# A change to a kernel

A Trainium2 kernel in raw Bass. Each change is traced through the code before it is run; then its result is given, and at the end why.

## The inputs

From the reference program:

~~~python
D_MODEL = 1024
BATCH = 1
SEQ = 512
DEPTH = 1
DEC_BATCH = 8
DEC_SEQ = 16
PAST_LEN = 1024
CHUNK = 64
GM_CHUNK = 128
GM_HEADS = 8
GM_HEAD_DIM = 128
GM_WIDTH = GM_HEADS * GM_HEAD_DIM
SSD_HEADS = 16
SSD_HEAD_DIM = 64
SSD_WIDTH = SSD_HEADS * SSD_HEAD_DIM
SSD_GROUPS = 2
SSD_STATE = 128
CONV_W = 4
CONV_DIM = SSD_WIDTH + 2 * SSD_GROUPS * SSD_STATE
D_MIX = GM_WIDTH + SSD_WIDTH
D_IN_PROJ = 2 * GM_WIDTH + SSD_WIDTH + CONV_DIM + SSD_HEADS
D_FF = 2816
N_MOD = 9
EPS = 1e-6
kernel_name = "hymba_gmlp_ssd_macaron_adaln_stream"
_drawn_inputs = setup_inputs
def setup_inputs(seed: int = 0) -> dict:
    key = jax.random.key(seed)
    ks = jax.random.split(key, 25)
    f32 = jnp.float32
    def nrm(k, shape, s):
        return jax.random.normal(k, shape, f32) * s
    dt0 = jnp.exp(jax.random.uniform(ks[17], (DEPTH, SSD_HEADS), f32, math.log(1e-3), math.log(1e-1)))
    return {
        "x_prompt": nrm(ks[0], (BATCH, SEQ, D_MODEL), 1.0),
        "x_sample": nrm(ks[1], (DEC_BATCH, DEC_SEQ, D_MODEL), 1.0),
        "state_ssm": nrm(ks[2], (DEPTH, DEC_BATCH, SSD_HEADS, SSD_HEAD_DIM, SSD_STATE), 0.1),
        "state_conv": nrm(ks[3], (DEPTH, DEC_BATCH, CONV_W - 1, CONV_DIM), 0.5),
        "c_prompt": nrm(ks[4], (BATCH, D_MODEL), 1.0),
        "c_sample": nrm(ks[5], (DEC_BATCH, D_MODEL), 1.0),
        "w_ada": nrm(ks[6], (DEPTH, D_MODEL, N_MOD * D_MODEL), 0.5 * D_MODEL ** -0.5),
        "b_ada": nrm(ks[7], (DEPTH, N_MOD * D_MODEL), 0.02),
        "norm_g": 1.0 + nrm(ks[8], (DEPTH, 3, D_MODEL), 0.02),
        "ffn_w1": nrm(ks[9], (DEPTH, 2, D_MODEL, 2 * D_FF), D_MODEL ** -0.5),
        "ffn_w2": nrm(ks[10], (DEPTH, 2, D_FF, D_MODEL), D_FF ** -0.5),
        "w_in": nrm(ks[11], (DEPTH, D_MODEL, D_IN_PROJ), D_MODEL ** -0.5),
        "gm_norm_g": 1.0 + nrm(ks[12], (DEPTH, GM_WIDTH), 0.02),
        "gm_ws": nrm(ks[13], (DEPTH, GM_HEADS, GM_CHUNK, GM_CHUNK), GM_CHUNK ** -0.5),
        "gm_b": 1.0 + nrm(ks[14], (DEPTH, GM_HEADS, GM_CHUNK), 0.02),
        "conv_w": nrm(ks[15], (DEPTH, CONV_W, CONV_DIM), CONV_W ** -0.5),
        "conv_b": nrm(ks[16], (DEPTH, CONV_DIM), 0.02),
        "dt_bias": dt0 + jnp.log(-jnp.expm1(-dt0)),
        "a_log": jnp.log(jax.random.uniform(ks[18], (DEPTH, SSD_HEADS), f32, 1.0, 16.0)),
        "d_skip": 1.0 + nrm(ks[19], (DEPTH, SSD_HEADS), 0.1),
        "ssd_norm_g": 1.0 + nrm(ks[20], (DEPTH, SSD_WIDTH), 0.02),
        "w_out": nrm(ks[21], (DEPTH, D_MIX, D_MODEL), D_MIX ** -0.5),
        "final_norm_g": 1.0 + nrm(ks[22], (D_MODEL,), 0.02),
        "w_ada_final": nrm(ks[23], (D_MODEL, 2 * D_MODEL), 0.5 * D_MODEL ** -0.5),
        "b_ada_final": nrm(ks[24], (2 * D_MODEL,), 0.02),
    }
def setup_inputs(seed=0):
    import zlib
    import numpy as np
    out = dict(_drawn_inputs(seed))
    spreads = {}
    factors = {'gm_norm_g': 8.398,
     'gm_b': 46.035,
     'd_skip': 5.295,
     'ssd_norm_g': 32.939,
     'final_norm_g': 2.875,
     'b_ada_final': 2.833}
    for name, (base, spread) in spreads.items():
        noise = np.random.default_rng([zlib.crc32(name.encode()), seed]).standard_normal(out[name].shape)
        drawn = base * np.exp(spread * noise) if base else spread * noise
        out[name] = __import__('jax').numpy.asarray(drawn.astype(out[name].dtype))
    for name, factor in factors.items():
        out[name] = (out[name] * factor).astype(out[name].dtype)
    return out
~~~

## The kernel

This version passes the check below. Parts that the changes do not touch are left out, as marked.

~~~python
from contextlib import ExitStack
import concourse.bass as bass
from concourse import mybir
F32 = mybir.dt.float32
F32R = mybir.dt.float32r
ACT = mybir.ActivationFunctionType
ALU = mybir.AluOpType
AX = mybir.AxisListType
P = 128
D_MODEL = 1024
SEQ = 512
DEC_BATCH = 8
# ... lines 13 to 18 left out
KD = D_MODEL // P
# ... lines 20 to 26 left out
KQ = KD // 2
WB = KQ * P
# ... lines 29 to 71 left out
DUO_GAP = (12, 14)
def trunk_program(nc, x_prompt, x_sample, state_ssm, state_conv, c_prompt, c_sample, w_ada, b_ada, norm_g,
# ... lines 74 to 100 left out
    after = sb("after", [P, 2, P])
# ... lines 102 to 109 left out
    eps_t = sb("eps_t", [P, 1])
    rcol = sb("rcol", [P, TT])
    warm = sb("warm", [P, 1])
# ... lines 113 to 124 left out
    hidf = sb("hidf", [P, 2 * KQ * TOK], stack=plain)
    hnf = sb("hnf", [P, KQ * 3 * TOK], stack=plain)
    plain.close()
    hid_hi = sb("hid_hi", [P, KQ * TOK], F32R, reg)
    hid_lo = sb("hid_lo", [P, KQ * TOK], F32R, reg)
    tT = sb("tT", [P, KQ * 3 * TOK], F32R, reg)
# ... lines 131 to 196 left out
    sb("below_y", [P, 2 * KQ * TOK], stack=reg)
# ... lines 198 to 218 left out
    d_mm, d_row, d_tr, d_sum = sem("d_mm"), sem("d_row"), sem("d_tr"), sem("d_sum")
# ... lines 220 to 230 left out
    hnf_ready, t_sum, thi_ready, t_ready = sem("hnf_ready"), sem("t_sum"), sem("thi_ready"), sem("t_ready")
# ... lines 232 to 321 left out
    def hn_f(f):
        kk, odd = f % KQ, f // KQ
        return hnf[:, kk * 3 * TOK + odd * TOK:kk * 3 * TOK + (odd + 1) * TOK]
# ... lines 325 to 327 left out
    def t1_f(kk):
        o = (kk // 2 * KQ + KQ - 1) * TOK + kk % 2 * HALF
        return hidf[:, o:o + HALF]
    def t1_two(q):
        return hidf[:, (q * KQ + KQ - 1) * TOK:(q * KQ + KQ) * TOK].rearrange("p (k x) -> p k x", k=2)
# ... lines 333 to 343 left out
    b11, t1, b21, b22 = quarter(0, 0), quarter(0, 1), quarter(KQ, 0), quarter(KQ, 1)
# ... lines 345 to 362 left out
    for part, kh in enumerate(PARTS):
# ... lines 364 to 369 left out
        JOB_END += [BLK_DOWN[-1] + KQ, BLK_DOWN[-1] + KD]
# ... lines 371 to 381 left out
    def job_of(b):
        kind, p, j = BLOCK[b]
        return JOB_PAIR[p] if kind != "down" else JOB_DOWN[p] + j // KQ
# ... lines 385 to 395 left out
    def source_of(fi, b):
        kind, p, j = BLOCK[b]
        w = raw[raw_of(fi, job_of(b))]
        if kind == "down":
            c = j % KQ
# ... lines 401 to 414 left out
    def third_beside(fi, part):
        return fi == 1 and PARTS[part] == KQ - 1
# ... lines 417 to 423 left out
    def lane_of(duo):
        return int(duo in (DUO_GAP[0] + 1, DUO_GAP[1] + 1))
    def duo_raw(duo, j):
        return gap_raw[int(duo > DUO_GAP[1])][j] if lane_of(duo) else sraw[j][:, :]
    def duo_in(duo, j):
        if lane_of(duo):
            return g_in[j], 16 * (FIRST_RAW.count(2 + j) + 1 + int(duo > DUO_GAP[1]))
        return s_in[j], 16 * (FIRST_RAW.count(j) + duo + 1 - int(duo > DUO_GAP[0]) - int(duo > DUO_GAP[1]))
# ... lines 432 to 472 left out
    def _(sp):
# ... lines 474 to 482 left out
        def load_duo(duo, js=range(2)):
            m = ADA_FIRST + 2 * duo
            src, c = (wada, m) if m < ADA_MAIN else (wadaf, m - ADA_MAIN)
            if duo == DUO_GAP[0] + 1:
                sp.wait_ge(blk_done, BLK_DOWN[-1])
            elif not lane_of(duo):
                wait(sp, d_mm, duo)
# ... lines 490 to 506 left out
        def load_first_weights(odd):
            for d in range(2):
                c = 2 * d + odd
                sp.dma_start(kxn(raw[raw_of(0, 0)][:, c * WB:(c + 1) * WB], KQ, P),
                             w1[0][:, odd * KQ:(odd + 1) * KQ, d * D_FF:d * D_FF + P]).then_inc(first_in[odd], 16)
# ... lines 512 to 553 left out
        load_duo(DUO_GAP[0] + 1)
# ... lines 555 to 591 left out
        for i in range(KD // 2):
# ... lines 593 to 598 left out
            if i:
                load_duo(DUO_GAP[1] + int(i == 3), ((0,), (1,), range(2))[i - 1])
        sp.wait_ge(wlo_done, U_END)
        load_job(1, 1)
        load_ffn(1, 2, {2: DUO_GAP[1] + 2, JOB_PAIR[5] + 2: DUO_GAP[1] + 3})
# ... lines 604 to 611 left out
    def _(pool):
# ... lines 613 to 633 left out
        nc.gpsimd.memset(eps_t[:, :], EPS).then_inc(masks_done, 1)
        def first_product(j):
            f = FIRST_TILE[j]
            st.done(nc.gpsimd.tensor_tensor(out=hn_f(f)[:, SEQ:TOK], in0=xT[:, f * TOK + SEQ:(f + 1) * TOK],
                                            in1=rT[:, SEQ:TOK], op=ALU.mult))
        def norm_samples(m, used0, shift, scale):
# ... lines 640 to 649 left out
            for j in range(KD):
                f = FIRST_TILE[j] if m == 0 else j if used0 else j // 2 + KQ * (j % 2)
                t = tms[f % 2][:, :] if used0 else hn_f(f)[:, SEQ:TOK]
# ... lines 653 to 724 left out
    def _(pe):
# ... lines 726 to 848 left out
        def duo_rows(duo):
# ... lines 850 to 855 left out
            for kk in range(KQ):
                for j in range(2):
                    for kh in range(2):
                        k, q = kh * KQ + kk, 2 * j + kh
                        last = mm(q_rows[lane_of(duo)][q * QUAD:(q + 1) * QUAD, :], c_f32[:, k, :],
                                  kxn(duo_raw(duo, j), KD, ADA_COLS)[:, k, :], start=(kk == 0), stop=(kk == KQ - 1))
            last.then_inc(d_mm, 1)
# ... lines 863 to 877 left out
        def plain_first(fi):
            g = fi * NB
            order = [j // 2 + KQ * (j % 2) for j in range(KD)] if fi else FIRST_TILE
            rows, cols = (FIRST_ROWS, FIRST_COLS) if fi == 0 else ({}, {})
            for j, k in enumerate(order):
                odd, kk = divmod(k, KQ)
# ... lines 884 to 906 left out
        def plain_pair(fi, p):
            b = BLK_PAIR[p]
            for d in range(2):
                for odd in range(2):
# ... lines 911 to 915 left out
                    for kk in range(KQ):
                        k = odd * KQ + kk
# ... lines 918 to 923 left out
        def product(fi, b, out, block, first, groups=None):
            pe.wait_ge(blk_lo, fi * NB + b + 1)
            whi_, wlo_ = (slot_of(fi, b, lo, WB) for lo in range(2))
            for kk in range(KQ):
# ... lines 928 to 930 left out
                for t, (w, a) in enumerate(((whi_, a_hi), (whi_, a_lo), (wlo_, a_hi))):
                    last = mm(out, w[:, kk * P:(kk + 1) * P], a, start=(first and kk == 0 and t == 0),
                              stop=(kk == KQ - 1 and t == 2), skip_group_check=not first)
            last.then_inc(blk_done, 1)
        def wino_pair(fi, p, cols):
# ... lines 936 to 940 left out
            if p == PLAIN:
# ... lines 942 to 949 left out
                pe.wait_ge(t_ready, 6 * fi + KQ + 2)
# ... lines 951 to 970 left out
        def first_downs(fi, part):
            b, kt, third = fi * NB + BLK_DOWN[part], PARTS[part], third_beside(fi, part)
            other = kt - 1 if kt == KQ - 1 else kt - 2
# ... lines 974 to 1044 left out
        def ffn(fi):
            cols = None
            for part, kh in enumerate(PARTS):
                for p in range(PART0[part], PART0[part] + kh):
# ... lines 1049 to 1059 left out
                    if fi == 1 and p == 0:
                        duo_cols(DUO_GAP[1])
                        duo_cols(DUO_GAP[1] + 1)
# ... lines 1063 to 1076 left out
        pe.wait_ge(d_sum, DUO_GAP[0])
# ... lines 1078 to 1081 left out
        for q in range(2):
            duo_rows(DUO_GAP[0] + q)
# ... lines 1084 to 1086 left out
        for q in range(2):
            duo_cols(DUO_GAP[0] + q)
# ... lines 1089 to 1096 left out
        pe.wait_ge(d_sum, DUO_GAP[0] + 2)
# ... lines 1098 to 1321 left out
        for q in range(2):
            duo_rows(DUO_GAP[1] + q)
# ... lines 1324 to 1332 left out
    def _(act):
        st = Steps(act, act_step)
        A = nc.scalar.activation
# ... lines 1336 to 1342 left out
            if not isinstance(i, int) or n + 2 * i not in (U_X + 2, U_OG + 2):
                wait(act, unit_done, i * 2 + (n - 1))
            A(weights(n, i, 0, w), wraw[p][:, 0:w], ACT.Copy).then_inc(whi_done, 1)
        def done(n, i=0):
            act.wait_ge(unit_done, i * 2 + (n + 1))
        def blk(fi, b):
            if b >= NB:
                return
            kind, p, j = BLOCK[b]
            if kind == "wino" and j in S_AT:
                act.wait_ge(s_sum, 4 * wino_before(fi, p) + (FIRST_S_AT if p == PLAIN else S_AT)[j])
            elif fi == 0 and kind == "plain" and p == 0:
                act.wait_ge(first_in[j // 2], 32)
            else:
                act.wait_ge(raw_in[raw_of(fi, job_of(b))], raw_count(fi, job_of(b)))
            if b >= SLOTS:
                act.wait_ge(blk_done, fi * NB + b - SLOTS + 1)
            elif fi:
                act.wait_ge(unit_done, U_OY if b < 3 else U_END)
            A(slot_as(fi, b, 0), source_of(fi, b), ACT.Copy).then_inc(blk_hi, 1)
        def rms_root(m):
            act.wait_ge(rms_mm, m)
            A(rcol[:, :], pC[:, 0:TOK].rearrange("p (c x) -> p c x", x=P)[:, :, 0], ACT.Sqrt, bias=eps_t[:, 0:1]
              ).then_inc(rms_sqrt, 1)
        def copy_r(m):
            src = pC if m else acc[0]
            act.wait_ge(r_tr, 2 * m + 1)
            A(rT[:, SEQ:TOK], src[:, SEQ:TOK], ACT.Copy).then_inc(rs_ready, 1)
            act.wait_ge(r_tr, 2 * m + 2)
            A(rT[:, 0:SEQ], src[:, 0:SEQ], ACT.Copy).then_inc(rinv_ready, 1)
        def sqrt_table():
            A(warm[:, :], eps_t[:, :], ACT.Sqrt)
        def z_prompt(f):
            wait(act, z_tr, f - 1)
            A(tmp[f % 2][:, 0:SEQ], xT[:, f * TOK:f * TOK + SEQ], ACT.Copy, scale=modc[:, 10 * KD + f, 0:1]
              ).then_inc(prod_ready, 1)
        def z_row(f):
            act.wait_ge(z_tr, f + 1)
            A(y_row[:, :, f * P:(f + 1) * P], z_bank_of(f)[:, 0:TOK].rearrange("p (c n) -> p c n", c=TT), ACT.Copy
              ).then_inc(z_rowed, 1)
        def last_square(m, ready):
            act.wait_ge(xhalf_ready, LAST_SQUARE[m] + 1)
            A(half_of(sq, 0), half_of(tile(xT, KD - 1), 0), ACT.Square).then_inc(sqhalf_ready, 1)
            act.wait_ge(x_ready, ready)
            A(half_of(sq, 1), half_of(tile(xT, KD - 1), 1), ACT.Square).then_inc(sq_ready, 1)
        def norm(m, hn0, shift):
            for f in range(KD):
                b = modc[:, shift + f, 0:1]
                act.wait_ge(prod_ready, prod0[0] + f + 1)
                act.wait_ge(tms_ready, tms0[0] + f + 1)
                A(tile(hn_hi, f), tmp[f % 2][:, :], ACT.Identity, bias=b).then_inc(nhi_ready, 1)
            prod0[0] += KD
            tms0[0] += KD
        prod0, tms0 = [0], [0]
        def shifted(fi, order, j, shift):
            t, k = hn_f(order[j])[:, 0:SEQ], shift + order[j]
            act.wait_ge(prod_ready, prod0[0] + j + 1)
            if fi == 0:
                act.wait_ge(mod_ready, j // 2 + 1)
            A(t, t, ACT.Identity, bias=modc[:, k, 0:1], scale=modc[:, KD + k, 0:1]).then_inc(hnf_ready, 1)
        def high(fi, order, j):
            act.wait_ge(hnf_ready, fi * KD + j + 1)
            act.wait_ge(tms_ready, tms0[0] + j + 1)
            A(tile(hn_hi, order[j]), hn_f(order[j]), ACT.Copy).then_inc(nhi_ready, 1)
        def norm_first():
            def row(s):
                act.wait_ge(ch_mm, s + 1)
                wait(act, ch_tr, s - 1)
                A(ada_row[s % 2][:, :], ch_rows[s % 2], ACT.Copy).then_inc(ch_row, 1)
            row(0)
            row(1)
            blk(0, 0)
            blk(0, 1)
            shifted(0, FIRST_TILE, 0, 0)
            high(0, FIRST_TILE, 0)
            shifted(0, FIRST_TILE, 1, 0)
            high(0, FIRST_TILE, 1)
            row(2)
            row(3)
            for j in range(2, KD, 2):
# ... lines 1423 to 1428 stand in the diff
                if j + 2 < KD:
                    row(j + 2)
# ... lines 1431 to 1437 stand in the diff
            order = [j // 2 + KQ * (j % 2) for j in range(KD)]
            shifted(1, order, 0, shift)
            high(1, order, 0)
            shifted(1, order, 1, shift)
            for j in range(1, KD):
                if j + 1 < KD:
                    shifted(1, order, j + 1, shift)
                high(1, order, j)
            A(warm[:, :], eps_t[:, :], ACT.Silu)
            prod0[0] += KD
            tms0[0] += KD
        act.dma_start(b_row[0:N_MOD * KD, :], b_ada[0].rearrange("(r c) -> r c", c=P)).then_inc(setup_in, 16)
        act.dma_start(b_row[N_MOD * KD:MODT, :], b_ada_final.rearrange("(r c) -> r c", c=P)).then_inc(setup_in, 16)
        for r, src in ((R_NORM, norm_g[0].rearrange("a (r c) -> (a r) c", c=P)),
                       (R_FINAL, final_norm_g.rearrange("(r c) -> r c", c=P)),
                       (R_SSDN, ssd_norm_g[0].rearrange("(r c) -> r c", c=P)),
                       (R_CW, conv_w[0].rearrange("a (r c) -> (a r) c", c=P)),
                       (R_CB, conv_b[0].rearrange("(r c) -> r c", c=P))):
            act.dma_start(p_row[r:r + src.shape[0], :], src).then_inc(setup_in, 16)
        act.wait_ge(pool_step, 2)
        A(warm[:, :], ident[:, 0:1], ACT.Silu)
        for c in range(TT):
            act.wait_ge(x_in[c], 16)
            A(hn_lo[:, 0:D_MODEL], x_row[c][:, :], ACT.Square, accum_out=rcol[:, c:c + 1]).then_inc(tok_sq, 1)
            act.wait_ge(tok_sq, c + 1)
            if c == 1:
                act.wait_ge(c_in, 32)
                A(c_sil[:, :], c_row[:, :], ACT.Silu).then_inc(c_silu, 1)
        act.wait_ge(masks_done, 1)
        A(rcol[:, :], rcol[:, :], ACT.Sqrt, bias=eps_t[:, 0:1], scale=1.0 / D_MODEL).then_inc(rms_sqrt, 1)
        act.wait_ge(c_tr, 1)
        c_cols = pB[:, 0:KD * NSTR].rearrange("p (k c) -> p k c", c=NSTR)
        A(c_f32[:, :, 0:NSTR], c_cols, ACT.Copy).then_inc(c_used, 1)
        copy_r(0)
        def duo_row(duo):
            lane = lane_of(duo)
            act.wait_ge(d_mm, duo + 1 + int(duo in DUO_GAP))
            if not lane:
                wait(act, d_tr, duo)
            A(srow[:, lane * ADA_COLS:(lane + 1) * ADA_COLS], q_rows[lane], ACT.Copy).then_inc(d_row, 1)
        def t_high(fi, kk):
            act.wait_ge(t_sum, 3 * (KQ * fi + kk + 1))
            A(t_part(0, kk, 0, 1), t2_f(kk), ACT.Copy)
            A(t_part(0, kk, 1, 3), t34_f(kk)[:, :], ACT.Copy).then_inc(thi_ready, 1)
        def t1_high(fi):
            act.wait_ge(blk_done, fi * NB + BLK_PAIR[PLAIN])
            for q in range(2):
                A(hn_hi[:, 2 * q * TOK:2 * (q + 1) * TOK].rearrange("p (k x) -> p k x", k=2)[:, :, HALF:TOK],
                  t1_two(q), ACT.Copy).then_inc(thi_ready, 1)
        def hid_high(fi, p):
            act.wait_ge(hidp_done, fi * N_PAIR + p + 1)
            A(tile(hid_hi, p - PART0[PART_OF[p]]), hidp[:, :], ACT.Copy).then_inc(hhi_ready, 1)
        def plain_pair(fi, p):
            b = BLK_PAIR[p]
            act.wait_ge(blk_done, fi * NB + b + 2)
            A(split2(silg[:, :]), halves(acc[0]), ACT.Silu).then_inc(silu_done, 1)
            if p == 0:
                blk(fi, 5)
                blk(fi, 6)
            if p == 0:
                t_high(fi, 0)
                blk(fi, b + 7)
                t_high(fi, 1)
                hid_high(fi, p)
                blk(fi, b + 8)
                return
            t_high(fi, 2)
            blk(fi, b + 5)
            t_high(fi, 3)
            blk(fi, b + 6)
            t1_high(fi)
        def wino_pair(fi, p):
            b, n = BLK_PAIR[p], wino_before(fi, p)
            x = x_bank[p % 2]
            def snapshot(name, bank, done):
                act.wait_ge(blk_done, fi * NB + b + done)
                A(snaps[name], bank, ACT.Copy).then_inc(snap, 1)
            if p != PLAIN + 1:
                snapshot("s0", x, 1)
            if p == PLAIN:
# ... lines 1518 to 1555 left out
            A(silg[:, 0:HALF], c11, ACT.Silu)
            act.wait_ge(blk_done, fi * NB + b + 7)
            A(silg[:, HALF:TOK], x, ACT.Silu).then_inc(silu_done, 1)
# ... lines 1559 to 1604 left out
        for q in range(2):
            duo_row(DUO_GAP[0] + q)
# ... lines 1607 to 1625 left out
        def xbc_out(n, i, j):
# ... lines 1627 to 1633 left out
            A(dst[:, 0:SEQ], cacc[:, 0:SEQ], ACT.Silu)
            A(by_stream(dst[:, SEQ:TOK]), by_stream(cacc[:, PAD_P:PAD], PAD_S)[:, :, 0:DEC_SEQ],
              ACT.Silu).then_inc(xcv_ready, 1)
# ... lines 1637 to 1697 left out
        def silu_z(j):
            n = U_Z + j
            done(n)
            A(split2(tile(zs, j)), halves(acc[n % 2]), ACT.Silu).then_inc(acc_free[n % 2], 1)
# ... lines 1702 to 1730 left out
        def v_stats(h):
# ... lines 1732 to 1734 left out
            A(stat[:, 3, :], stat[:, 2, :], ACT.Sqrt, bias=eps_t[:, 0:1], scale=1.0 / P).then_inc(vstd_ready, 1)
# ... lines 1736 to 1796 left out
        for q in range(2):
            duo_row(DUO_GAP[1] + q)
# ... lines 1799 to 1804 left out
    def _(dve):
# ... lines 1806 to 1851 left out
        def first_sum(fi, b):
            w = raw[raw_of(fi, job_of(b))]
            dve.wait_ge(raw_in[raw_of(fi, job_of(b))], raw_count(fi, job_of(b)))
            if wino_before(fi, BLOCK[b][1]):
                dve.wait_ge(blk_lo, last_low[4])
            s_add(s1w[:, :], w[:, 2 * WB:3 * WB], w[:, 3 * WB:4 * WB], ALU.add)
        def second_sum(fi, b):
            w = raw[raw_of(fi, job_of(b))]
            dve.wait_ge(s_sum, 4 * wino_before(fi, BLOCK[b][1]) + 1)
            s_add(w[:, 2 * WB:3 * WB], w[:, 0:WB], w[:, 2 * WB:3 * WB], ALU.subtract)
        def third_sum(fi, b):
            n = wino_before(fi, BLOCK[b][1])
            if n:
                dve.wait_ge(blk_lo, last_low[2])
            dve.wait_ge(s_sum, 4 * n + (1 if BLOCK[b][1] == PLAIN else 2))
            s_add(s2w[:, :], s1w[:, :], raw[raw_of(fi, job_of(b))][:, 0:WB], ALU.subtract)
        def first_sums(fi, b):
            if b not in BLOCK or BLOCK[b][0] != "wino" or BLOCK[b][2] or BLOCK[b][1] == PLAIN or (fi, b) in summed:
                return
            summed.add((fi, b))
            first_sum(fi, b)
            second_sum(fi, b)
        summed, last_low = set(), {}
        def blk(fi, b):
            if b >= NB:
                return
            kind, p, j = BLOCK[b]
            w = raw[raw_of(fi, job_of(b))]
            if kind == "wino":
                n = wino_before(fi, p)
                first_sums(fi, b)
                if j == 1 and p > PLAIN:
                    third_sum(fi, b)
                if j == 3:
                    dve.wait_ge(s_sum, 4 * n + 3)
                    dve.wait_ge(blk_lo, fi * NB + b - 2)
                    s_add(w[:, 0:WB], w[:, WB:2 * WB], s2w[:, :], ALU.subtract)
            dve.wait_ge(blk_hi, fi * NB + b + 1)
            V.tensor_tensor(out=slot_as(fi, b, 1), in0=source_of(fi, b), in1=slot_as(fi, b, 0).bitcast(F32),
                            op=ALU.subtract).then_inc(blk_lo, 1)
            if kind == "wino":
                last_low[j] = fi * NB + b + 1
        def add_square(k, square=sq):
            dve.wait_ge(sq_ready, k + 1)
            V.tensor_tensor(out=ssum[:, :], in0=ssum[:, :], in1=square[:, :], op=ALU.add).then_inc(sq_added, 1)
        def r_of(m):
            dve.wait_ge(rms_sqrt, m + 1)
            V.reciprocal(out=rcol[:, :], in_=rcol[:, :]).then_inc(rcol_ready, 1)
        def times_r(f, n=TOK):
            V.tensor_tensor(out=hn_f(f)[:, 0:n], in0=xT[:, f * TOK:f * TOK + n], in1=rT[:, 0:n], op=ALU.mult
                            ).then_inc(prod_ready, 1)
        def low(j, f):
            dve.wait_ge(nhi_ready, nhi0[0] + j + 1)
            V.tensor_tensor(out=tile(hn_lo, f), in0=hn_f(f), in1=tile(hn_hi, f).bitcast(F32), op=ALU.subtract
                            ).then_inc(hn_ready, 1)
        def first_samples(j):
            f = FIRST_TILE[j]
            tv = by_stream(hn_f(f)[:, SEQ:TOK])
            scale, shift = (modc[:, q + f, 1:NSTR].unsqueeze(2).broadcast_to([P, DEC_BATCH, DEC_SEQ]) for q in (KD, 0))
            dve.wait_ge(prod_ready, j + 1)
            st.done(V.tensor_tensor(out=tv, in0=tv, in1=scale, op=ALU.mult))
            wait(dve, tms_ready, j)
            V.tensor_tensor(out=tv, in0=tv, in1=shift, op=ALU.add).then_inc(tms_ready, 1)
        def norm_first():
            dve.wait_ge(rinv_ready, 1)
            for j in range(KQ):
                times_r(FIRST_TILE[j], SEQ if j % 2 else TOK)
            first_scale(0)
            first_samples(0)
            blk(0, 0)
            blk(0, 1)
            low(0, FIRST_TILE[0])
            low(1, FIRST_TILE[1])
            for j in range(KQ, KD):
                times_r(FIRST_TILE[j], SEQ if j % 2 else TOK)
            for j in range(2, KD, 2):
                first_scale(j // 2)
                first_samples(j)
                if j == KQ:
                    blk(0, 2)
# ... lines 1932 to 1937 stand in the diff
            order = [j // 2 + KQ * (j % 2) for j in range(KD)]
            dve.wait_ge(rinv_ready, m + 1)
            times_r(order[0], SEQ)
            times_r(order[1])
# ... lines 1942 to 1948 stand in the diff
            def prod(f):
                V.scalar_tensor_tensor(out=tmp[f % 2][:, 0:SEQ], in0=xT[:, f * TOK:f * TOK + SEQ],
                                       scalar=modc[:, scale + f, 0:1], in1=rT[:, 0:SEQ],
                                       op0=ALU.mult, op1=ALU.mult).then_inc(prod_ready, 1)
            prod(0)
            for f in range(KD):
                if f == 1:
                    dve.wait_ge(ssum_zero, (1, 2, 0, 3)[m])
                if f + 1 < KD:
                    if f >= 1:
                        dve.wait_ge(hn_ready, nhi0[0] + f)
                    prod(f + 1)
                dve.wait_ge(nhi_ready, nhi0[0] + f + 1)
                V.scalar_tensor_tensor(out=tile(hn_lo, f), in0=tmp[f % 2][:, :], scalar=modc[:, shift + f, 0:1],
                                       in1=tile(hn_hi, f).bitcast(F32), op0=ALU.add, op1=ALU.subtract
                                       ).then_inc(hn_ready, 1)
            nhi0[0] += KD
        nhi0 = [0]
        dve.wait_ge(masks_done, 1)
        V.tensor_reduce(out=quadsum[:, :], in_=ident[:, :].rearrange("p (q c) -> p c q", c=QUAD),
                        axis=AX.X, op=ALU.add).then_inc(quads_done, 1)
        for c in range(TT):
            dve.wait_ge(xt_tr, c + 1)
            V.tensor_copy(xT[:, :].rearrange("p (f t) -> p f t", t=TOK)[:, :, c * P:(c + 1) * P],
                          acc[c % 2][:, :].rearrange("p (f t) -> p f t", t=P)).then_inc(xt_done, 1)
        r_of(0)
        dve.wait_ge(par_tr, 1)
        V.tensor_copy(b_col[:, :], pB[:, BANK:BANK + MODT])
        V.tensor_copy(par[:, :], pB[:, BANK + P:BANK + P + N_PAR]).then_inc(quads_done, 1)
        dve.wait_ge(quads_done, 2)
        def duo_sum(duo):
            dve.wait_ge(d_tr, duo + 1 + int(duo in DUO_GAP))
            base = 2 * ADA_FIRST + 4 * duo
            out = modc[:, base:base + 4, :].rearrange("p (j t) c -> p j t c", t=2)
            part = q_cols[lane_of(duo)].rearrange("p (t j h c) -> p h j t c", t=2, j=2, c=QUAD)[:, :, :, :, 0:NSTR]
            bias = b_col[:, base:base + 4].rearrange("p (j t) -> p j t", t=2).unsqueeze(3)
            st.done(V.tensor_tensor(out=out, in0=part[:, 0], in1=bias.broadcast_to([P, 2, 2, NSTR]), op=ALU.add))
            V.tensor_tensor(out=out, in0=part[:, 1], in1=out, op=ALU.add).then_inc(d_sum, 1)
        def first_scale(q):
            for s in (2 * q, 2 * q + 1):
                dve.wait_ge(ch_tr, s + 1)
                m = 2 * FIRST_CHUNK[s]
                V.tensor_tensor(out=modc[:, m:m + 2, :], in0=ch_cols[s % 2].rearrange("p (f c) -> p f c", c=NSTR),
                                in1=b_col[:, m:m + 2].unsqueeze(2).broadcast_to([P, 2, NSTR]), op=ALU.add
                                ).then_inc(ch_sum, 1)
            dve.wait_ge(ch_sum, 2 * q + 2)
            g = par[:, R_NORM + m - KD:R_NORM + m - KD + 2].unsqueeze(2).broadcast_to([P, 2, NSTR])
            v = modc[:, m:m + 2, :]
            V.scalar_tensor_tensor(out=v, in0=v, scalar=1.0, in1=g, op0=ALU.add, op1=ALU.mult).then_inc(mod_ready, 1)
            dve.wait_ge(mod_ready, q + 1)
        def norm_scale(row, scale):
            g = par[:, row:row + KD].unsqueeze(2).broadcast_to([P, KD, NSTR])
            v = modc[:, scale:scale + KD, :]
            return V.scalar_tensor_tensor(out=v, in0=v, scalar=1.0, in1=g, op0=ALU.add, op1=ALU.mult)
        def spread_gate(q, factor):
            v = modc[:, (3 * q + 2) * KD:(3 * q + 3) * KD, :]
            g = gate[:, q, :].rearrange("p (f g) -> p f g", f=KD)
            V.tensor_scalar(out=g[:, :, 0:GRP - DEC_BATCH],
                            in0=v[:, :, 0:1].broadcast_to([P, KD, GRP - DEC_BATCH]),
# ... lines 2008 to 2024 stand in the diff
                            op=ALU.subtract)
            V.tensor_tensor(out=t_part(1, kk, 1, 3), in0=t34_f(kk)[:, :], in1=t_part(0, kk, 1, 3).bitcast(F32),
                            op=ALU.subtract).then_inc(t_ready, 1)
        def t1_low(fi):
            for q in range(2):
                dve.wait_ge(thi_ready, 6 * fi + KQ + q + 1)
                dst, high = (t[:, 2 * q * TOK:2 * (q + 1) * TOK].rearrange("p (k x) -> p k x", k=2)[:, :, HALF:TOK]
                             for t in (hn_lo, hn_hi))
                V.tensor_tensor(out=dst, in0=t1_two(q), in1=high.bitcast(F32), op=ALU.subtract).then_inc(t_ready, 1)
        def hid_low(fi, p):
            dve.wait_ge(hhi_ready, fi * N_PAIR + p + 1)
            i = p - PART0[PART_OF[p]]
            V.tensor_tensor(out=tile(hid_lo, i), in0=hidp[:, :], in1=tile(hid_hi, i).bitcast(F32), op=ALU.subtract
                            ).then_inc(hid_ready, 1)
        def gated_pair(fi, p):
            dve.wait_ge(blk_done, fi * NB + BLK_PAIR[p] + 4)
            dve.wait_ge(silu_done, fi * N_PAIR + p + 1)
            V.tensor_tensor(out=split2(hidp[:, :]), in0=split2(silg[:, :]), in1=halves(acc[1]), op=ALU.mult
                            ).then_inc(hidp_done, 1)
# ... lines 2044 to 2050 stand in the diff
                gated_pair(fi, p)
                t_low(fi, 0)
                blk(fi, b + 7)
                t_low(fi, 1)
                hid_low(fi, p)
                blk(fi, b + 8)
                return
            first_sum(fi, b + 4)
            t_sums(fi, 2)
            third_sum(fi, b + 4)
            t_sums(fi, 3)
            t_low(fi, 2)
            blk(fi, b + 5)
            t_low(fi, 3)
            blk(fi, b + 6)
            second_sum(fi, b + 4)
            t1_low(fi)
            blk(fi, b + 7)
        def first_c11(fi, p):
            n = wino_before(fi, p)
            dve.wait_ge(blk_done, fi * NB + BLK_PAIR[p] + 2)
            dve.wait_ge(snap, 4 * n + 1)
            dve.wait_ge(hidp_done, fi * N_PAIR + p)
            V.tensor_tensor(out=c11, in0=snaps["s0"], in1=w_bank, op=ALU.add).then_inc(c_sum, 1)
        def wino_pair(fi, p, cols):
            b, n = BLK_PAIR[p], wino_before(fi, p)
            if p == PLAIN:
                blk(fi, b + 4)
                gated_pair(fi, p - 1)
                blk(fi, b + 5)
                first_c11(fi, p)
                hid_low(fi, p - 1)
                blk(fi, b + 6)
                if cols is not None:
                    duo_sum(cols)
                blk(fi, b + 7)
                dve.wait_ge(blk_done, fi * NB + b + 6)
            else:
                blk(fi, b + 7)
                blk(fi, b + 8)
                if cols is not None:
                    duo_sum(cols)
                blk(fi, b + 9)
                dve.wait_ge(blk_done, fi * NB + b + 4)
                dve.wait_ge(snap, 4 * n + 3)
            dve.wait_ge(hid_ready, fi * N_PAIR + p)
            V.tensor_tensor(out=c21, in0=snaps["s1"], in1=z_bank, op=ALU.add).then_inc(c_sum, 1)
            if p == PLAIN:
                blk(fi, b + 8)
                blk(fi, b + 9)
            blk(fi, b + 10)
            dve.wait_ge(snap, 4 * n + 4)
            V.tensor_tensor(out=c22, in0=snaps["s2"], in1=snaps["p7"], op=ALU.add).then_inc(c_sum, 1)
            blk(fi, b + 11)
            if p > PLAIN:
                dve.wait_ge(blk_done, fi * NB + b + 6)
                dve.wait_ge(hidp_done, fi * N_PAIR + p)
                V.tensor_tensor(out=c11, in0=snaps["s0"], in1=w_bank, op=ALU.add).then_inc(c_sum, 1)
            blk(fi, b + 12)
            first_sums(fi, b + 14)
            dve.wait_ge(silu_done, fi * N_PAIR + p + 1)
            dve.wait_ge(c_sum, 3 * n + 2 + int(p == PLAIN))
            V.tensor_tensor(out=hidp[:, :], in0=silg[:, :], in1=hidp[:, :], op=ALU.mult).then_inc(hidp_done, 1)
            blk(fi, b + 13)
            hid_low(fi, p)
        def down(fi, part, d, q, between):
            b, last = fi * NB + BLK_DOWN[part] + d, part == len(PARTS) - 1
            used = (down_used, (fi * len(PARTS) + part) * KD + d + 1)
            a = down_halves(fi, part, d)
            if last:
                wait(dve, x_ready, 2 * KD * fi + d)
            if last and d == KD - 1:
                add_gated_by_halves((1, 4)[fi], a, q, (blk_done, b + 1), used, between)
                return
            dve.wait_ge(blk_done, b + 1)
            x = tile(xT, d)
            gated_samples(a, q, d)
            gated_prompt(x, a, q, d, 0, HALF)
            gated_prompt(x, a, q, d, HALF, SEQ).then_inc(down_used, 1)
            dve.wait_ge(*used)
# ... lines 2131 to 2135 left out
        def ffn(fi, q, sq0):
            cols = None
            for part, kh in enumerate(PARTS):
                for p in range(PART0[part], PART0[part] + kh):
# ... lines 2140 to 2143 left out
                    if fi == 1 and p == 0:
                        duo_sum(DUO_GAP[1])
                        duo_sum(DUO_GAP[1] + 1)
# ... lines 2147 to 2155 left out
                for d in range(KD):
# ... lines 2157 to 2174 left out
                    if part == len(PARTS) - 1 and d == 2 and fi == 0:
                        dve.wait_ge(d_sum, DUO_GAP[0])
# ... lines 2177 to 2225 left out
        for q in range(2):
            duo_sum(DUO_GAP[0] + q)
        xbc(U_X + 1, 0, 1)
        dve.wait_ge(d_sum, DUO_GAP[0] + 2)
# ... lines 2230 to 2525 left out
~~~

## The check

Each version is built for the chip and then run in the instruction-level simulator with its race detector on. The run must end, and the outputs must be finite and agree with the reference within bounds. A version can fail by a data race, a semaphore race, a deadlock, NaN or inf, wrong values, a read of memory that it has not written, or a refusal by the build. The simulator fills memory that was never written with NaN and refuses most reads of bytes that still belong to an earlier tile. The race detector takes semaphore waits and drains, with what follows from them, as order. Queue order serves between TensorE's matmuls and transposes, except in the row-tile case below; on another engine it does not order a compute instruction's write after an earlier compute instruction's read, whatever the distance. It also counts as data races, when nothing orders them, two engines on one PSUM bank and 32-partition quadrant, reads included; two matmuls from different row tiles of one tiling mode into one bank and quadrant; and two Pool instructions in which different Q7 cores both read or both write the same 16 partitions, the cores being counted from each operand's start partition. A wait on an engine's compute instruction covers its earlier compute instructions. Most reads of SBUF or PSUM bytes last written under another tensor's name are refused, padding included.

## Change 1, to the kernel above

~~~diff
--- before.py
+++ after.py
@@ -1423,6 +1423,8 @@
                 if j == KQ:
                     blk(0, 2)
                     blk(0, 3)
+                if j == KD - 2:
+                    A(warm[:, :], eps_t[:, :], ACT.Silu)
                 shifted(0, FIRST_TILE, j, 0)
                 high(0, FIRST_TILE, j)
                 shifted(0, FIRST_TILE, j + 1, 0)
@@ -1431,7 +1433,6 @@
                 high(0, FIRST_TILE, j + 1)
                 if j + 2 < KD:
                     row(j + 3)
-            A(warm[:, :], eps_t[:, :], ACT.Silu)
             prod0[0] += KD
             tms0[0] += KD
         def norm_ffn(shift):
@@ -1932,6 +1933,8 @@
                 low(j, FIRST_TILE[j])
                 if j == KQ:
                     blk(0, 3)
+                if j == KD - 2:
+                    t_sums_one(0, 0)
                 low(j + 1, FIRST_TILE[j + 1])
             nhi0[0] += KD
         def norm_ffn(m):
@@ -1942,7 +1945,11 @@
             for j, f in enumerate(order):
                 if j + 2 < KD:
                     times_r(order[j + 2])
+                if j == KD - 2:
+                    dve.wait_ge(d_mm, DUO_GAP[1] + 2)
+                    t_sums_one(1, 0)
                 low(j, f)
+            t_sums_three(1, 0)
             nhi0[0] += KD
         def norm(m, shift, scale):
             dve.wait_ge(rinv_ready, m + 1)
@@ -2008,17 +2015,22 @@
                             scalar1=factor, scalar2=None, op0=ALU.mult)
             st.done(V.tensor_scalar(out=g[:, :, GRP - DEC_BATCH:GRP], in0=v[:, :, 1:NSTR],
                                     scalar1=factor, scalar2=None, op0=ALU.mult))
-        def t_sums(fi, kk):
-            a, b, n = hn_f(kk), hn_f(kk + KQ), 3 * (KQ * fi + kk)
+        def t_sums_one(fi, kk):
+            a = hn_f(kk)
             if kk >= 2:
                 dve.wait_ge(t_ready, 6 * fi + kk - 1)
             V.tensor_tensor(out=t1_f(kk), in0=half_of(a, 1), in1=half_of(a, 0), op=ALU.subtract).then_inc(t_sum, 1)
+        def t_sums_three(fi, kk):
+            a, b, n = hn_f(kk), hn_f(kk + KQ), 3 * (KQ * fi + kk)
             V.tensor_tensor(out=half_of(t34_f(kk), 0), in0=half_of(b, 1), in1=half_of(a, 1), op=ALU.subtract)
             dve.wait_ge(t_sum, n + 1)
             V.tensor_tensor(out=t2_f(kk), in0=half_of(b, 1), in1=t1_f(kk), op=ALU.subtract).then_inc(t_sum, 1)
             dve.wait_ge(t_sum, n + 2)
             V.tensor_tensor(out=half_of(t34_f(kk), 1), in0=half_of(b, 0), in1=t2_f(kk), op=ALU.subtract
                             ).then_inc(t_sum, 1)
+        def t_sums(fi, kk):
+            t_sums_one(fi, kk)
+            t_sums_three(fi, kk)
         def t_low(fi, kk):
             dve.wait_ge(thi_ready, 6 * fi + kk + 1)
             V.tensor_tensor(out=t_part(1, kk, 0, 1), in0=t2_f(kk), in1=t_part(0, kk, 0, 1).bitcast(F32),
@@ -2044,7 +2056,8 @@
         def plain_pair(fi, p):
             b = BLK_PAIR[p]
             if p == 0:
-                t_sums(fi, 0)
+                if fi == 0:
+                    t_sums_three(0, 0)
                 blk(fi, 5)
                 blk(fi, 6)
                 t_sums(fi, 1)
~~~

### Trace

1. The hunks in order.
- ACT `norm_first`: the dummy `A(warm[:, :], eps_t[:, :], ACT.Silu)` moves from after the loop to j == KD - 2 = 6. It touches `warm` and `eps_t`.
- DVE `norm_first`: `t_sums_one(0, 0)` is added between `low(6)` and `low(7)`. It touches `hnf`, `hidf` and `t_sum`.
- DVE `norm_ffn`: at j = 6 a wait on `d_mm` and `t_sums_one(1, 0)` are added, and `t_sums_three(1, 0)` follows the loop.
- `t_sums` is split into `t_sums_one` (t1) and `t_sums_three` (t34 half 0, t2, t34 half 1).
- DVE `plain_pair`: `t_sums(fi, 0)` becomes `t_sums_three(0, 0)` for fi = 0 only.

2. Does the moved Silu change a value or race? `warm` receives a throwaway result, and no printed line reads it. The following ACT calls in the loop are Identity and Copy, which the Trainium skill lists as fillers of every table set, so a Silu set serves them. `eps_t` is ordered by `act.wait_ge(masks_done, 1)` before the first Sqrt. The previous printed write of `warm`, the Silu on `ident`, is followed by `act.wait_ge(tok_sq, c + 1)` on ACT's own later increment, and that wait covers the earlier instruction. Closed.

3. Is every count of `t_sum` still right? For fi = 0, kk = 0, n = 0: t1 brings it to 1, `dve.wait_ge(t_sum, n + 1)` asks 1, t2 brings 2, and the last sum brings 3. For kk = 1, n = 3 gives 4, 5, 6. After kk = 3 the value is 12. For fi = 1, kk = 0, n = 12: t1 in `norm_ffn` gives 13, and the three-part function waits 13 and 14 and ends at 15. ACT `t_high(1, 0)` waits 3 * (4 + 0 + 1) = 15. `plain_pair(1, 0)` skips both parts, then calls `t_sums(1, 1)` with n = 15. No sum is made twice or omitted, and all increments stay on DVE in the old relative order. Closed.

4. Are the inputs of t1 ready in `norm_first`? It reads both halves of `hn_f(0)`, 640 columns (TOK, from 512 prompt and 128 sample tokens). The prompt columns come from `shifted` on ACT (`hnf_ready`); the samples come from DVE or Pool (`tms_ready`). `high` waits on both before it increments `nhi_ready`, and `low(6, ...)` waits `nhi_ready` >= 7, covering the first seven entries of `FIRST_TILE`. That list is left out. Could tile 0 be its last entry? `first_scale(q)` handles two adjacent modulation tiles, `modc[:, m:m + 2, :]` with m even, so tile 0 starts a pair and belongs to the even position of it, provided the list follows the chunk order that `shifted` consumes through `mod_ready, j // 2 + 1`. Even positions are at most 6, so seven entries cover it.

5. Is the destination free at that time? `t1_f(0)` is `hidf[:, 3 * TOK:3 * TOK + HALF]`, columns 1920 to 2239. Early users of those bytes could be input staging or the first modulation weights; the allocation is partly left out. At j = 6 DVE has run `first_scale(3)`, which waits `ch_tr` >= 8. The eighth transpose follows `row(7)`, which waited `ch_mm` >= 8, so every product of the first chunks has read its weights. The xT copies by DVE waited for all `xt_tr`. ACT's first write to `hid_hi` is `hid_high`, after `hidp_done`, in the pair. Between t1 and its reader t2 stand `low(7)`, whatever lines precede `plain_pair`, and the t34 half 0 sum; `low` writes `hn_lo`. The value survives under the name `hidf`.

6. Does t1 damage something that `low` or `high` still needs? It only reads `hnf` and writes `hidf`. `low(7)` reads another tile of `hnf` and its `hn_hi`. Reads against reads on SBUF by ACT and DVE are no race. Closed by the operands.

7. `norm_ffn`, fi = 1. `order` is 0, 4, 1, 5, 2, 6, 3, 7. At j = 6 `low` has run for j = 0 to 5, so `nhi_ready` covers tiles 0 and 4 in full. t1 reads tile 0; the three sums read tiles 0 and 4. Every input is finished, with samples included, since `high` waits `tms_ready` too. The last `times_r` is issued at j = 5 for order[7], tile 7, so it rewrites neither input.

8. What protected the destinations in fi = 1 before? DVE's `blk(1, 4)` stood before the pair and waited on the `blk_hi` of ACT's `blk(1, 4)`, which follows the row copies and their `d_mm` 16; that implies the rows' products were complete. Now the sums run ahead of it. The new line `dve.wait_ge(d_mm, DUO_GAP[1] + 2)` asks 16. ACT's `duo_row(14)` asks 14 + 1 + 1 = 16 and `duo_row(15)` asks 16, so 16 is exactly the completion of both duos, the last readers of `gap_raw[1]`. A matmul's read of raw weights in the reused region is therefore ordered. What of the transposes that `d_tr` counts? They read the row buffer `srow` and write `q_cols`; the sums write `hidf`, `t34_f` and `t2_f`. The definitions of the latter two are left out, so an overlap cannot be shown; a name overlap with `srow` has no printed support.

9. Can the `d_mm` wait hang? PE issues `duo_rows(14)` and `duo_rows(15)` at its tail, and the matching `duo_cols` are inside `ffn(1)`, which needs their rows, so the rows precede `ffn(1)`. SP loads duo 14 after `wait(sp, d_mm, 14)`, a product of earlier duos, and duo 15 in the i == 3 pass; neither printed line needs a `norm_ffn` result. The waits inside `duo_rows` are partly left out. DVE's `duo_sum(14)` comes after `norm_ffn`, but it frees columns, which `duo_rows` writes nowhere: it writes `q_rows`. Earlier d_sum waits stop at `DUO_GAP[0] + 2` = 14. No cycle is seen.

10. Old contents of the t34 buffer and of the hid tile in fi = 1? For t34, fi = 0 reads ended with `t_low`, which waited on ACT's `thi_ready`. Later mixer users finished before `rinv_ready` m + 1: that normalisation needs the final x, and DVE forms x after the last output units. The t34 second half waits t_sum n + 2 before reading t2. The `t_ready` wait applies only to kk >= 2 and is unchanged; for kk = 2 it asks 6 * fi + 1, supplied by `t_low(fi, 0)` in the pair as before.

11. Operand legality: the subtractions are the same SBUF instructions with the same shapes, and no PSUM bank is touched by the moved sums. `t_sums_one` and `t_sums_three` are defined after `norm_first` in the text, but Python resolves them when the call runs, as it already does with `first_scale`.

12. Weighing: the riskiest new access is the write of `t1_f(0)` and the following t34 and t2 writes in fi = 1, ahead of `blk(1, 4)`; `dve.wait_ge(d_mm, DUO_GAP[1] + 2)` closes it for the weights in the gap. The fi = 0 write is closed by `ch_tr` 8 in `first_scale(3)`. What remains is unseen aliasing of `t34_f` and `t2_f`. The forecast is that the version passes.

Verdict before the run: it passes the check (chance of passing: 86 in 100).

### Result

The version passed the check. It also gave the right result on a Trainium2 chip.

## Why change 1 passed

A near version failed with a data race:

~~~text
RaceCondition: Single-core race (core 0)
WRITE(hidf) without proper synchronization with prior op READ(hidf) which is PE instruction #6451, but this WRITE is only synchronized with PE instructions through #6421.
Prior Instruction I-7100 :  PE Matmult out=[dt.float32@pB_set+33024:[[1024, 32], [1, 256]]] in=[dt.float32@hidf_set+1792:[[5120, 128], [1, 256]], dt.float32@c_f32_set+224:[[256, 128], [1, 32]]] start_tensor_calc=False stop_tensor_calc=True tile_size=(128, 32) tile_position=(0, 32) 
[cut]
~~~

From that version to this one:

~~~diff
--- before.py
+++ after.py
@@ -1947,4 +1947,5 @@
                     times_r(order[j + 2])
                 if j == KD - 2:
+                    dve.wait_ge(d_mm, DUO_GAP[1] + 2)
                     t_sums_one(1, 0)
                 low(j, f)
~~~

The fragile access is the early `t_sums_one(1, 0)`. It writes `t1_f(0)`, `hidf` columns 1920 to 2239, while PE may still be taking a modulation duo's weights from that buffer. `lane_of` is 1 for duo 15, so `duo_raw` gives `gap_raw[1]`; duo 14 uses `sraw`.

The message shows a PE read of `hidf_set+1792`, 256 wide, against `c_f32_set+224`. With 32 columns per k, 224 is k = 7, and 7 * 256 = 1792. Columns 1792 to 2047 overlap t1 in 1920 to 2047. Tile position (0, 32) is q = 1, hence j = 0, kh = 1, the stop product of that group in `duo_rows`. The WRITE is not named; likely it is t1, the statement the differing line guards.

The near version lacks only `dve.wait_ge(d_mm, DUO_GAP[1] + 2)`. Each `duo_rows` ends in `last.then_inc(d_mm, 1)`, so 16 means duos 0 to 15 are done, and the check counts a wait as covering PE's earlier instructions. In the kernel before the change, `t_sums(1, 0)` came after DVE's `blk(1, 4)`, which waits on the `blk_hi` of ACT's `blk(1, 4)`, behind the row copies that wait `d_mm` 16.

The deciding rule, from the check and the message: a write needs a semaphore path from every earlier read on another engine.

The trace in hindsight. The forecast was right. Step 8 decided it: it found the new wait, the value 16, and the weight reads it orders. One phrase there is false: "both duos, the last readers of `gap_raw[1]`". Only duo 15 reads `gap_raw[1]`; `lane_of(14)` is 0, so duo 14 reads `sraw`. The wait is needed for duo 15 alone.

Steps 4, 5, 8 and 10 rest partly on left-out lines: `FIRST_TILE`, the early users of `hidf`, the definitions of `t34_f` and `t2_f`, and the mixer's use of their bytes. The pass settles for the simulated run that none of these races and that the wait of step 9 does not hang.

To carry over. When a write is moved ahead of a block whose waits covered it only indirectly, list the other engines' reads still open on those bytes, here weights parked in a reused buffer, and check that a new wait reaches the last of them.
